# A change to a kernel

A Trainium2 kernel in Tile for eight cores. Each change is traced through the code before it is run; then its result is given, and at the end why.

## The inputs

From the reference program:

~~~python
D_MODEL = 1024
BATCH = 1
SEQ = 512
DEPTH = 2
CTX_LEN = 256
GRID_W = 64
N_EVEN = (DEPTH + 1) // 2
N_ODD = DEPTH // 2
EPS = 1e-6
M_HEADS = 4
M_HEAD_DIM = D_MODEL // M_HEADS
M_WIDTH = M_HEADS * M_HEAD_DIM
M_CHUNK = 128
M_CONV = 3
P_WINDOWS = (2, 4, 8, 16)
P_GROUPS = len(P_WINDOWS)
P_GROUP_DIM = D_MODEL // P_GROUPS
P_WIDTH = P_GROUPS * P_GROUP_DIM
AB_WIDTH = M_WIDTH + P_WIDTH
N_GATE = 4 * M_HEADS
GATE_OFF = 5 * M_WIDTH + 2 * P_WIDTH
AB_IN = GATE_OFF + N_GATE
A_HEADS = 16
A_KV_HEADS = 4
A_GROUP = A_HEADS // A_KV_HEADS
A_HEAD_DIM = D_MODEL // A_HEADS
A_WIDTH = A_HEADS * A_HEAD_DIM
A_KV_WIDTH = A_KV_HEADS * A_HEAD_DIM
A_WINDOW = 128
A_BLOCK = 128
A_BAND = A_BLOCK + 2 * A_WINDOW
ROPE_BASE = 10000.0
C_IN = 2 * A_WIDTH + 2 * A_KV_WIDTH
kernel_name = 'hybrid_mlstm_pool_swa_diffusion_trunk'
f32 = jnp.float32
_drawn_inputs = setup_float32
def setup_float32(seed: int = 0) -> dict:
    key = jax.random.key(0)
    ks = jax.random.split(key, 20)
    nrm = lambda k, shape, s: jax.random.normal(k, shape, f32) * s
    kg = jax.random.split(ks[9], 2)
    i_bias = nrm(kg[0], (N_EVEN, 2, M_HEADS), 0.1)
    f_bias = jnp.linspace(3.0, 6.0, M_HEADS, dtype=f32) + nrm(kg[1], (N_EVEN, 2, M_HEADS), 0.1)
    return {
        'x': nrm(ks[0], (BATCH, SEQ, D_MODEL), 1.0),
        'c': nrm(ks[1], (BATCH, D_MODEL), 1.0),
        'ctx': nrm(ks[2], (BATCH, CTX_LEN, D_MODEL), 1.0),
        'c_ctx': nrm(ks[3], (D_MODEL,), 1.0),
        'w_mod': nrm(ks[4], (DEPTH, D_MODEL, 3 * D_MODEL), 0.5 * D_MODEL ** -0.5),
        'b_mod': nrm(ks[5], (DEPTH, 3 * D_MODEL), 0.01),
        'g_pre': 1.0 + nrm(ks[6], (DEPTH, D_MODEL), 0.02),
        'g_post': 1.0 + nrm(ks[7], (DEPTH, D_MODEL), 0.02),
        'ab_w_in': nrm(ks[8], (N_EVEN, D_MODEL, AB_IN), D_MODEL ** -0.5),
        'ab_b_gate': jnp.stack([i_bias, f_bias], axis=2).reshape(N_EVEN, N_GATE),
        'ab_conv': nrm(ks[10], (N_EVEN, M_CONV, 2 * M_WIDTH), M_CONV ** -0.5),
        'ab_mnorm': 1.0 + nrm(ks[11], (N_EVEN, M_WIDTH), 0.02),
        'ab_pool_w': nrm(ks[12], (N_EVEN, P_GROUPS, P_GROUP_DIM, P_GROUP_DIM), P_GROUP_DIM ** -0.5),
        'ab_pool_scale': 1.0 + nrm(ks[13], (N_EVEN, P_WIDTH), 0.02),
        'ab_w_out': nrm(ks[14], (N_EVEN, AB_WIDTH, D_MODEL), AB_WIDTH ** -0.5),
        'c_w_in': nrm(ks[15], (N_ODD, D_MODEL, C_IN), D_MODEL ** -0.5),
        'c_sink': nrm(ks[16], (N_ODD, A_HEADS), 1.0),
        'c_w_out': nrm(ks[17], (N_ODD, A_WIDTH, D_MODEL), A_WIDTH ** -0.5),
    }
def setup_float32(seed=0):
    import zlib
    import numpy as np
    out = dict(_drawn_inputs(seed))
    spreads = {}
    factors = {'g_pre': 3.705, 'g_post': 7.055, 'ab_mnorm': 22.064, 'ab_pool_scale': 8.0, 'c_sink': 64.0}
    for name, (base, spread) in spreads.items():
        noise = np.random.default_rng([zlib.crc32(name.encode()), seed]).standard_normal(out[name].shape)
        drawn = base * np.exp(spread * noise) if base else spread * noise
        out[name] = __import__('jax').numpy.asarray(drawn.astype(out[name].dtype))
    for name, factor in factors.items():
        out[name] = (out[name] * factor).astype(out[name].dtype)
    return out
def setup_inputs():
    return {k: jnp.asarray(v).astype(jnp.bfloat16) for k, v in setup_float32(0).items()}
~~~

## The kernel

This version passes the check below. Parts that the changes do not touch are left out, as marked.

~~~python
from contextlib import ExitStack
import numpy as np
import ml_dtypes
import concourse.bass as bass
from concourse import mybir
from concourse.replica_groups import (
    PhysicalAddress,
    get_dma_mask_from_physical,
    logical_to_physical_core_id,
)
BF = mybir.dt.bfloat16
HF = mybir.dt.float16
F32 = mybir.dt.float32
AF = mybir.ActivationFunctionType
OP = mybir.AluOpType
ET = mybir.EngineType
AX = mybir.AxisListType
# ... lines 18 to 31 left out
def _tables():
    ta = np.zeros((8, 128, 160), np.float32)
    tg = np.zeros((8, 128, 1024), np.float32)
    tm = np.zeros((8, 128, 768), np.float32)
    tf = np.zeros((8, 128, 192), np.float32)
    for r in range(8):
# ... lines 38 to 46 left out
        for tap in range(3):
            src = (2 - 2 * hf, 1, 2 * hf)[tap]
            for a in range(2):
                for j in range(2):
                    ta[r, src * 16 + a * 8 + h * 2 + j, 144 + tap * 4 + a * 2 + j] = 1
# ... lines 52 to 71 left out
        for blk in range(2):
            for q in range(32):
                tq = (_qa(r), _qb(r))[blk] + q
                row = np.zeros(384)
                for R in range(8):
                    for i in range(32):
                        own = (_qa(R), _qb(R))[blk] + i
                        if abs(own - tq) > 128:
                            row[R * 32 + i] = -BIG
                        if R < 4:
                            oth = (_qa(R), _qb(R))[1 - blk] + i
                            if abs(oth - tq) > 128:
                                row[256 + R * 32 + i] = -BIG
                for i4 in range(4):
                    tm[r, i4 * 32 + q, blk * 384:(blk + 1) * 384] = row
        inv = 10000.0 ** (-np.arange(16) / 16.0)
        for blk in range(2):
            for q in range(32):
                tq = (_qa(r), _qb(r))[blk] + q
                ang = np.concatenate([(tq // 64) * inv, (tq % 64) * inv])
                c, s = np.cos(ang), np.sin(ang)
                for d in range(64):
                    sg = -s[d // 2] if d % 2 == 0 else s[d // 2]
                    for two in range(2):
                        tf[r, two * 64 + d, blk * 32 + q] = c[d // 2]
                        tf[r, two * 64 + d, 64 + blk * 32 + q] = sg
# ... lines 98 to 106 left out
    return ta.astype(f16), tg.astype(f16), tm.astype(bf16), tf
def _static():
    ident = np.eye(128)
# ... lines 110 to 112 left out
    sb = np.concatenate([ident, swap], 1).astype(np.float16)
    i = np.arange(128)
    le = (i[:, None] <= i[None, :]).astype(np.float32)
    ge = le.T.copy()
# ... lines 117 to 122 left out
    sf = np.concatenate(
        [ident, ident[::-1], le, ge, (1 - le) * BIG, (1 - ge) * BIG, sel, pair], 1
    ).astype(bf16)
    return sb, sf
def _peer(arm, r):
    pa = arm.pa
    log = arm.logical - arm.logical % 8 + r
    phys = logical_to_physical_core_id(log % 128, pa.node_id)
    q = PhysicalAddress.from_phys(phys, node_id=pa.node_id)
    mask = get_dma_mask_from_physical(pa.phys, q.phys)
    return dict(pid=q.pnc, routing_id=q.rid, dma_engine_mask=mask)
def _engines(arm, r):
    log = arm.logical - arm.logical % 8 + r
    phys = logical_to_physical_core_id(log % 128, arm.pa.node_id)
    q = PhysicalAddress.from_phys(phys, node_id=arm.pa.node_id)
    return bin(get_dma_mask_from_physical(q.phys, arm.pa.phys)).count("1")
def kernel(tc, ins, outs):
    nc = tc.nc
    V, A, T, S, Pl = nc.vector, nc.scalar, nc.tensor, nc.sync, nc.gpsimd
    SYNC = mybir.DependencyInfo(mybir.DependencyClass.Sync, mybir.DependencyReason.DATA)
    def after(inst, other):
        tc.add_manual_dep(inst.ins, other.ins.name, SYNC, reason="throttle")
# ... lines 145 to 152 left out
    NLE, EXPS = "natural_log_exp_and_others", "exp_and_others"
    with (
        tc.sbuf_pool(name="sb", bufs=1) as sb,
        tc.sbuf_pool(name="wk", bufs=2) as wk,
        tc.tile_pool(name="dr", bufs=1, space=bass.MemoryType.DRAM) as dr,
        tc.manual_schedule(engines={ET.SP, ET.Activation, ET.PE}),
        ExitStack() as phase,
    ):
        ps = phase.enter_context(tc.psum_pool(name="ps", bufs=4))
        ps2 = phase.enter_context(tc.psum_pool(name="ps2", bufs=2))
        def pst():
            return ps.tile([128, 512], F32, name="ps1", tag="ps1")
        def psh():
            return ps.tile([128, 1024], HF, name="ps1b", tag="ps1")
        def pst2():
            return ps2.tile([128, 2, 512], F32, name="psd", tag="psd")
        wz = sb.tile([128, 512], BF, name="wz")
        V.memset(wz[:], 0.0)
        def warm(n):
            pw = pst()
            for _ in range(n):
                T.matmul(pw[:], lhsT=wz[:, 0:128], rhs=wz[:], start=True, stop=True)
        WM = ins["w_mod"].rearrange("l (k p) c -> l p k c", p=128)
        wmods = [sb.tile([128, 8, 384], BF, name="wmod0", tag="wmod")]
        vrc = sb.tile([16, 128], BF, name="vrc")
        vrm = sb.tile([80, 128], BF, name="vrm")
        vrv = sb.tile([48, 128], BF, name="vrv")
        sbt = sb.tile([128, 1280], HF, name="sbt")
        S.dma_start(out=vrc[0:8, :], in_=ins["c"][0].rearrange("(k p) -> k p", p=128))
        A.dma_start(out=vrc[8:16, :], in_=ins["c_ctx"].rearrange("(k p) -> k p", p=128))
        S.dma_start(out=sbt[:, 0:256], in_=SBt[:, 0:256])
        S.dma_start(out=wmods[0][:], in_=WM[0])
        A.preload_act_table_set(NLE)
        A.dma_start(out=vrm[0:48, :], in_=ins["b_mod"].rearrange("l (k p) -> (l k) p", p=128))
        A.dma_start(out=vrm[48:64, :], in_=ins["g_pre"].rearrange("l (k p) -> (l k) p", p=128))
# ... lines 188 to 192 left out
        x16 = sb.tile([128, 8, 1024], BF, name="x16", tag="x16")
        xt = x16[:, 0:4, :]
        xn = x16[:, 4:8, :].bitcast(HF)
        X, C = ins["x"][0], ins["ctx"][0]
        S.dma_start(out=xt[:, 1, :], in_=X[bass.ds(128 + 128 * hf, 128), :])
        S.dma_start(out=xt[:, 2, :], in_=X[bass.ds(384 * hf, 128), :])
# ... lines 199 to 201 left out
        S.dma_start(out=xt[8:16, 3, :], in_=X[bass.ds(256 - 8 * hf, 8), :])
        S.dma_start(out=xt[:, 0, :], in_=C[bass.ds(128 * hf, 128), :])
        A.dma_start(out=vrv[:], in_=ins["ab_conv"][0].rearrange("t (c p) -> (t c) p", p=128))
        brow = sb.tile([1, 16], BF, name="brow")
        A.dma_start(out=brow[:], in_=ins["ab_b_gate"][:, :])
        tf = sb.tile([128, 192], F32, name="tf")
        Wi = ins["ab_w_in"][0].rearrange("(k p) c -> p k c", p=128)
        wv = sb.tile([128, 8, 272], BF, name="wv", tag="wv")
        wkk = sb.tile([128, 8, 256], BF, name="wkk", tag="wkk")
        wq = sb.tile([128, 8, 256], BF, name="wq", tag="wq")
        w16 = sb.tile([128, 8, 1024], BF, name="w16", tag="w16")
# ... lines 213 to 218 left out
        sf = sb.tile([128, 1024], F32, name="sf")
        sfb = sb.tile([128, 1024], BF, name="sfb", tag="PX")
        S.dma_start(out=sfb[:], in_=SFt[:])
        Pl.tensor_copy(sf[:], sfb[:])
        identf, Jf, LE, GE = (sf[:, i * 128:(i + 1) * 128] for i in range(4))
        maskX, maskY = sf[:, 512:640], sf[:, 640:768]
        Gm = sb.tile([128, 1024], HF, name="Gm")
        poolw = sb.tile([128, 2, 256], BF, name="poolw")
        rowv = sb.tile([1, 512], BF, name="rowv")
        woA = sb.tile([128, 8, 1024], BF, name="woA", tag="woA")
        woB = sb.tile([128, 8, 1024], BF, name="woB", tag="woB")
        WO = ins["ab_w_out"][0].rearrange("(k p) c -> p k c", p=128)
        CW = ins["c_w_in"][0].rearrange("(k p) c -> p k c", p=128)
        CO = ins["c_w_out"][0].rearrange("(gp two i d) c -> two d gp i c", gp=2, two=2, i=4)
        cwkv = sb.tile([128, 8, 512], BF, name="cwkv")
        tm = sb.tile([128, 768], BF, name="tm")
        sinkr = sb.tile([4, 4], BF, name="sinkr")
        ident = sbt[:, 0:128]
        swap = sbt[:, 128:256]
# ... lines 238 to 241 left out
        ones_b = sb.tile([128, 128], BF, name="ones_b")
# ... lines 243 to 245 left out
        def rsqrt(out, ss, n, p):
            A.activation(out, ss, AF.Ln, scale=1.0 / n, bias=epsc[0:p, :])
            A.activation(out, out, AF.Exp, scale=-0.5)
        warm(7)
        pcs_ = pst()
        T.matmul(pcs_[:, 0:16], lhsT=vrc[:], rhs=ident[0:16, 0:16], start=True, stop=True)
        e16 = sb.tile([128, 16], F32, name="e16")
        A.activation(e16[:], pcs_[:, 0:16], AF.Exp, scale=-1.0)
        V.tensor_scalar(e16[:], e16[:], 1.0, None, OP.add)
        V.reciprocal(e16[:], e16[:])
        cs = sb.tile([128, 8, 2], HF, name="cs")
        V.tensor_tensor(cs[:].rearrange("p k j -> p j k"), pcs_[:, 0:16].rearrange("p (j k) -> p j k", j=2),
                        e16[:].rearrange("p (j k) -> p j k", j=2), OP.mult)
        trig = []
        def mod_send(l):
            pm = pst()
# ... lines 262 to 274 left out
        def mod_finish(l, ev):
            md = sb.tile([128, 24, 2], F32, name=f"md{l}")
            V.tensor_tensor(
                md[:], ev[:].rearrange("p r (c j) -> p (r c) j", j=2),
                bmod[:, l, :].rearrange("p (c o) -> p c o", o=1).broadcast_to([128, 24, 2]), OP.add,
            )
            gs = sb.tile([128, 2, 8], F32, name=f"gs{l}")
            for j in range(2):
                V.scalar_tensor_tensor(gs[:, j, :], md[:, 8:16, j], 1.0, gpre[:, l * 8:(l + 1) * 8], OP.add, OP.mult)
# ... lines 284 to 286 left out
        pvt = pst()
        T.matmul(pvt[:, 0:64], lhsT=vrm[0:64, :], rhs=ident[0:64, 0:64], start=True, stop=True)
        vc = sb.tile([128, 64], F32, name="vc")
        A.copy(vc[:], pvt[:, 0:64])
        bmod = vc[:, 0:48].rearrange("p (l c) -> p l c", l=2)
        gpre = vc[:, 48:64]
        warm(6)
# ... lines 294 to 298 left out
        junk = sb.tile([128, 1024], BF, name="junk")
        junk2 = sb.tile([128, 1024], BF, name="junk2", tag="PY")
# ... lines 301 to 303 left out
        for t, p, eng in TT:
            if eng == 0:
                A.activation(junk[0:p, :], xt[0:p, t, :], AF.Square, accum_out=ss[0:p, t:t + 1])
            else:
                V.scalar_tensor_tensor(junk2[0:p, :], xt[0:p, t, :], 1.0, xt[0:p, t, :], OP.mult, OP.mult,
                                       accum_out=ss[0:p, t:t + 1])
            rsqrt(rs0[0:p, t:t + 1], ss[0:p, t:t + 1], 1024, p)
            V.tensor_scalar(xn[0:p, t, :], xt[0:p, t, :], rs0[0:p, t:t + 1], None, OP.mult)
            for k in range(8):
                dst = pT[k // 4][:, k % 4, :]
                if t < 3:
                    T.transpose(dst[:, OFF[t]:OFF[t] + 128], xn[:, t, k * 128:(k + 1) * 128], perm)
                else:
                    T.transpose(dst[:, 0:288].rearrange("p (a b) -> p a b", b=144)[:, :, 0:8],
                                xn[0:16, 3, k * 128:(k + 1) * 128], permh)
        pvt = pst()
        T.matmul(pvt[:, 64:76], lhsT=vrv[:], rhs=tb[0:48, 144:156], start=True, stop=True)
        cvw = sb.tile([128, 12], F32, name="cvw")
        A.copy(cvw[:], pvt[:, 64:76])
        md0, gs0 = mod_finish(0, ev0)
        KO = (0, 1, 6, 2, 3, 7, 4, 5)
        for k in KO:
            src = pT[k // 4][:, k % 4, :]
            for j, (lo, hi) in enumerate(((144, 408), (0, 136))):
                if k < 6:
                    V.tensor_scalar(hxT[:, k, lo:hi], src[:, lo:hi], gs0[:, j, k:k + 1], md0[:, k, j:j + 1], OP.mult, OP.add)
                else:
                    A.activation(hxT[:, k, lo:hi], src[:, lo:hi], AF.Identity, scale=gs0[:, j, k:k + 1], bias=md0[:, k, j:j + 1])
# ... lines 332 to 340 left out
        def conv(pp, dst, ci, j):
            wp, wm, wn = (cvw[:, tap * 4 + ci * 2 + j:tap * 4 + ci * 2 + j + 1] for tap in range(3))
            y1 = wk.tile([128, 400], F32, name="cy1", tag="cy1")
            A.activation(y1[:], pp[:, 1:401], AF.Identity, scale=wm)
            V.scalar_tensor_tensor(y1[:], pp[:, 0:400], wp, y1[:], OP.mult, OP.add)
            V.scalar_tensor_tensor(dst[:, j, 0:128], pp[:, 2:130], wn, y1[:, 0:128], OP.mult, OP.add)
            return V.scalar_tensor_tensor(dst[:, j, 128:384], pp[:, 146:402], wn, y1[:, 144:400], OP.mult, OP.add)
        warm(3)
        pvs = {t: pst() for t in (1, 2, 0)}
        for t in (1, 2, 0):
            for k in KO:
                T.matmul(pvs[t][:, 0:272], lhsT=hxT[:, k, OFF[t]:OFF[t] + 128], rhs=wv[:, k, :], start=k == 0, stop=k == 5)
            T.matmul(pvs[t][:, 256:272], lhsT=ones_b[0:1, :], rhs=brow[:], start=False, stop=True, skip_group_check=True)
            V.tensor_copy(g16[:, t, :], pvs[t][:, 256:272])
            A.copy(vown[:, t, 0:256], pvs[t][:, 0:256])
        gsel = sb.tile([128, 3, 4, 16], F32, name="gsel")
        g4 = sb.tile([128, 3, 4], F32, name="g4")
        V.tensor_tensor(
            gsel[:],
            g16[:].rearrange("p t (o c) -> p t o c", o=1).broadcast_to([128, 3, 4, 16]),
            tf[:, 128:192].rearrange("p (o f c) -> p o f c", o=1, f=4).broadcast_to([128, 3, 4, 16]),
            OP.mult,
        )
        V.tensor_reduce(g4[:], gsel[:], axis=AX.X, op=OP.add)
# ... lines 365 to 367 left out
        V.scalar_tensor_tensor(fab[:], g4v[:, :, :, 1], -1.0, g4v[:, :, :, 1], OP.mult, OP.min)
        A.activation(fab[:], fab[:], AF.Exp)
        A.activation(fab[:], fab[:], AF.Ln, bias=1.0)
# ... lines 371 to 385 left out
        wmods.append(sb.tile([128, 8, 384], BF, name="wmod1", tag="wmod"))
# ... lines 387 to 389 left out
        xres = sb.tile([96, 1024], BF, name="xres", tag="wv")
        qa = ((pid + 4) % 8) * 32
        S.dma_start(out=xres[0:32, :], in_=X[bass.ds(qa, 32), :])
        S.dma_start(out=xres[32:48, :], in_=C[bass.ds(pid * 16, 16), :])
        S.dma_start(out=xres[48:80, :], in_=X[bass.ds(256 + pid * 32, 32), :])
        S.dma_start(out=xres[80:96, :], in_=C[bass.ds(128 + pid * 16, 16), :])
        gp_ = sb.tile([128, 3, 2, 2], F32, name="gp")
# ... lines 397 to 406 left out
        for j in range(2):
            pk_ = pst()
# ... lines 409 to 416 left out
        Pl.memset(sbt[:, 256:1280], 0.0)
        for m in range(2):
            for o in range(2):
                for e in range(2):
                    c0 = 256 + m * 512 + (o * 2 + e) * 128 + o * 64
                    Pl.tensor_copy(sbt[e * 64:e * 64 + 64, c0:c0 + 64],
                                   sbt[e * 64:e * 64 + 64, m * 128 + e * 64:m * 128 + e * 64 + 64])
        S.dma_start(out=sinkr[:], in_=ins["c_sink"][0].rearrange("(g i) -> g i", i=4))
        S.dma_start(out=tm[:], in_=core_rows(TM))
        cwz = sb.tile([128, 8, 1024], BF, name="cwz", tag="x16")
        S.dma_start(out=cwkv[:], in_=CW[:, :, 1024:1536])
        for i in range(4):
            S.dma_start(out=cwz[:, 2 * i:2 * i + 2, :], in_=CW[:, 2 * i:2 * i + 2, 1536:2560])
        A.preload_act_table_set(EXPS)
        def q_half(j):
            pq_ = pst()
# ... lines 433 to 437 left out
        def ug_tile(t):
            pp = pst()
            for k in range(8):
                T.matmul(pp[:, 0:256], lhsT=hxT[:, k, OFF[t]:OFF[t] + 128], rhs=wug[:, k, :], start=k == 0, stop=k == 7)
            A.copy(ugo[:, t, :], pp[:, 0:256])
# ... lines 443 to 461 left out
        for d in range(2):
            V.tensor_tensor_scan(off[:, d, :], ones_f[:, 0:6], arr[:, 1, d, :], 0.0, OP.mult, OP.add)
        V.tensor_tensor(off[:], off[:], arr[:, 1], OP.subtract)
        pc = pst()
        offv = off[:].rearrange("p d c -> p (d c)")
        for g, mat in enumerate((LE, GE)):
            T.matmul(pc[:, g * 12:(g + 1) * 12], lhsT=mat, rhs=lf, start=True, stop=False)
            T.matmul(pc[:, g * 12:(g + 1) * 12], lhsT=ones_f[:], rhs=offv, start=False, stop=True)
        ug_tile(2)
        pp = pst()
# ... lines 472 to 476 left out
        A.copy(ugh[:], pp[0:16, 0:256])
# ... lines 478 to 489 left out
        V.tensor_tensor(ac[:], am[:, 0], am[:, 1], OP.add)
        pr = pst()
        T.matmul(pr[0:12, 0:128], lhsT=am[:, 0].rearrange("p d c -> p (d c)"), rhs=identf, start=True, stop=False)
        T.matmul(pr[0:12, 0:128], lhsT=am[:, 1].rearrange("p d c -> p (d c)"), rhs=Jf, start=False, stop=True)
        prow = pst()
        T.matmul(prow[:], lhsT=ones_b[0:1, :], rhs=rowv[:], start=True, stop=True)
        wrow = sb.tile([128, 512], F32, name="wrow")
        A.activation(wrow[:, 0:256], prow[:, 0:256], AF.Copy, scale=0.25)
        A.activation(wrow[:, 256:512], prow[:, 256:512], AF.Copy, scale=0.5)
        pooled = sb.tile([128, 2, 384], HF, name="pooled")
        for j in range(2):
            pp = pst()
            js = slice(j * 128, (j + 1) * 128)
# ... lines 503 to 507 left out
            A.copy(pooled[:, j, :], pp[:, 0:384])
# ... lines 509 to 512 left out
        pr2 = pst()
        T.matmul(pr2[0:1, 0:12], lhsT=R1[:, 127:128], rhs=identf[0:12, 0:12], start=True, stop=True)
# ... lines 515 to 518 left out
        def send_tile(t, msg, c0, eng):
            pt = psh()
            for f in range(2):
                T.transpose(pt[:, f * 128:(f + 1) * 128], yb[:, t, c0 + f * 128:c0 + (f + 1) * 128], perm)
            msgv = msg[:].rearrange("p s (f c) -> p s f c", c=48)
            if t == 0:
                o_ap = msgv[:, :, :, 32:48].rearrange("p s f c -> p f s c")
                i_ap = pt[:, 0:256].rearrange("p (f s c) -> p f s c", f=2, s=8)
            else:
                o_ap = msgv[:, (t - 1) * 4:t * 4, :, 0:32].rearrange("p s f c -> p f s c")
                i_ap = pt[:, 0:256].rearrange("p (f s c) -> p f s c", f=2, s=4)
            (V.tensor_copy if eng == 0 else A.copy)(o_ap, i_ap)
        def pg_tile(t):
            pp = pst()
            for k in range(8):
                T.matmul(pp[:, 0:256], lhsT=hxT[:, k, OFF[t]:OFF[t] + 128], rhs=wpg[:, k, :], start=k == 0, stop=k == 7)
            th = wk.tile([128, 256], F32, name="th", tag="th")
            A.activation(th[:], pp[:, 0:256], AF.Tanh, scale=0.5)
            V.scalar_tensor_tensor(th[:], th[:], 1.0, pp[:, 0:256], OP.add, OP.mult)
            Pl.tensor_tensor(spg[:, t, :], th[:], wrow[:, 256:512], OP.mult)
        def mix_tile(t):
            pm = pst()
            for j in range(2):
                T.matmul(pm[:, 0:256], lhsT=pooled[:, j, t * 128:(t + 1) * 128], rhs=poolw[:, j, :], start=j == 0, stop=j == 1)
            V.tensor_tensor(yb[:, t, 256:512], pm[:, 0:256], spg[:, t, :], OP.mult)
# ... lines 544 to 550 left out
        pr3 = pst()
# ... lines 552 to 559 left out
        mcol = pst()
        for d in range(2):
            for t in range(3):
                row = d * 6 + OWNPOS[d][t]
                T.matmul(Mb[:, d, t * 128:(t + 1) * 128],
                         lhsT=identf[0:12, row:row + 1].broadcast_to([12, 128]),
                         rhs=M[:, d, :], start=True, stop=True)
            T.matmul(mcol[:, d * 12:(d + 1) * 12], lhsT=M[:, d, :], rhs=identf[0:12, 0:12], start=True, stop=True)
# ... lines 568 to 571 left out
        for d in range(2):
            for t in range(3):
                pos = OWNPOS[d][t]
                V.tensor_tensor(fl[:, t, d:d + 1], Bc[:, d, pos:pos + 1],
                                mcol[:, d * 12 + d * 6 + pos:d * 12 + d * 6 + pos + 1], OP.add)
        A.activation(fl[:], fl[:], AF.Exp, scale=-1.0)
# ... lines 578 to 583 left out
        for i, t in enumerate((1, 2, 0)):
            V.scalar_tensor_tensor(dX[:, i, :], Mb[:, 0, t * 128:(t + 1) * 128], acol(0, OWNPOS[0][t]), maskX,
                                   OP.subtract, OP.add)
        for i, t in enumerate((2, 1, 0)):
            V.scalar_tensor_tensor(dY[:, i, :], Mb[:, 1, t * 128:(t + 1) * 128], acol(1, OWNPOS[1][t]), maskY,
                                   OP.subtract, OP.add)
        A.activation(WX[:, 0:1152].rearrange("p (b c) -> p b c", c=384)[:, :, 0:128], dX[:], AF.Exp, scale=-1.0)
        A.activation(WY[:, 128:1280].rearrange("p (b c) -> p b c", c=384)[:, :, 0:128], dY[:], AF.Exp, scale=-1.0)
        def wexp(W, o, d, pos, lo, hi):
            A.activation(W[:, o:o + hi - lo], Mb[:, d, lo:hi], AF.Exp, scale=-1.0, bias=acol(d, pos))
# ... lines 594 to 603 left out
        def a2a(dst, src):
            with tc.collective(replica_groups=G8, shared_outs=[dst[:]], sems=1) as cc:
                (rs,) = cc.sems
                inc = cc.remote_dma_broadcast_einops(dst[:], src[:], remote_sem=rs, rearrange="R P S F -> S P R F")
                trig.append(cc.last_trigger)
                cc.wait_inc(rs, inc, acquire=[dst[:]])
# ... lines 610 to 612 left out
        ogt = sb.tile([128, 3, 256], F32, name="ogt", tag="ogt")
        szw = sb.tile([128, 3, 256], F32, name="szw", tag="szw")
        def oz_tile(t):
            pp = pst()
            for k in range(8):
                T.matmul(pp[:], lhsT=hxT[:, k, OFF[t]:OFF[t] + 128], rhs=woz[:, k, :], start=k == 0, stop=k == 7)
            A.activation(ogt[:, t, :], pp[:, 0:256], AF.Tanh, scale=0.5)
            th = wk.tile([128, 256], F32, name="th", tag="th")
            A.activation(th[:], pp[:, 256:512], AF.Tanh, scale=0.5)
            V.scalar_tensor_tensor(th[:], th[:], 1.0, pp[:, 256:512], OP.add, OP.mult)
            Pl.tensor_tensor(szw[:, t, :], th[:], wrow[:, 0:256], OP.mult)
        PX = sb.tile([128, 1792], HF, name="PX", tag="PX")
        PY = sb.tile([128, 1280], HF, name="PY", tag="PY")
        ISC = 1.0 / 16.0
        def score(src, t, lo):
            sp = pst()
            for j in range(2):
                T.matmul(sp[:, lo:384], lhsT=src[:, j, t * 128:(t + 1) * 128], rhs=qT[:, j, lo:384], start=j == 0, stop=j == 1)
            return sp
        def pmul(Pb, W, o, sp, lo, hi):
            V.scalar_tensor_tensor(Pb[:, o:o + hi - lo], sp[:, lo:hi], ISC, W[:, o:o + hi - lo], OP.mult, OP.mult)
        oz_tile(0)
        sp = score(kT, 0, 0)
        pmul(PX, WX, 768, sp, 0, 384)
        pmul(PY, WY, 896, sp, 0, 384)
        sp = score(kT, 1, 128)
        pmul(PX, WX, 0, sp, 128, 384)
        pmul(PY, WY, 512, sp, 128, 256)
        oz_tile(1)
        sp = score(kT, 2, 128)
        pmul(PX, WX, 384, sp, 256, 384)
        pmul(PY, WY, 0, sp, 128, 384)
        sp = score(kP, 0, 0)
        pmul(PX, WX, 1152, sp, 0, 384)
        pmul(PY, WY, 256, sp, 128, 384)
        oz_tile(2)
        A.preload_act_table_set(NLE)
        sp = score(kP, 1, 128)
        pmul(PX, WX, 1536, sp, 128, 384)
        sp = score(kP, 2, 128)
        pmul(PX, WX, 512, sp, 128, 384)
# ... lines 654 to 662 left out
        }
        ev1 = mod_send(1)
        den = pst()
        accs = []
        for t in range(3):
            pa = pst()
            for d, (Bk, Pb) in enumerate(((XB, PX), (YB, PY))):
                n = len(Bk[t])
                for i, (o, vv, vt) in enumerate(Bk[t]):
                    T.matmul(den[:, t * 2 + d:t * 2 + d + 1], lhsT=Pb[:, o:o + 128], rhs=vv[:, vt, 256:257], start=i == 0, stop=i == n - 1)
                for i, (o, vv, vt) in enumerate(Bk[t]):
                    T.matmul(pa[:, d * 256:d * 256 + 256], lhsT=Pb[:, o:o + 128], rhs=vv[:, vt, 0:256], start=i == 0, stop=i == n - 1)
            accs.append(pa)
        nd = sb.tile([128, 3, 2], F32, name="nd")
        denv = den[:, 0:6].rearrange("p (t d) -> p t d", d=2)
        V.scalar_tensor_tensor(nd[:], denv, -1.0, fl[:], OP.mult, OP.max)
        V.tensor_tensor(nd[:], denv, nd[:], OP.max)
        V.reciprocal(nd[:], nd[:])
        s1 = sb.tile([128, 2, 3], F32, name="s1")
        hA = sb.tile([128, 3, 256], F32, name="hA", tag="wq")
        for t in range(3):
            A.activation(hA[:, t, :], accs[t][:, 0:256], AF.Copy, scale=nd[:, t, 0:1])
        for t in range(3):
            V.scalar_tensor_tensor(hA[:, t, :], accs[t][:, 256:512], nd[:, t, 1:2], hA[:, t, :], OP.mult, OP.add)
            V.scalar_tensor_tensor(hA[:, t, :], ogt[:, t, :], 1.0, hA[:, t, :], OP.add, OP.mult)
            A.activation(junk[:, 0:256], hA[:, t, :], AF.Square, accum_out=s1[:, 0, t:t + 1])
        rsqrt(s1[:, 1, :], s1[:, 0, :], 1024, 128)
        for t in range(3):
            V.scalar_tensor_tensor(yb[:, t, 0:256], hA[:, t, :], s1[:, 1, t:t + 1], szw[:, t, :], OP.mult, OP.mult)
            send_tile(t, msgM, 0, 0)
        a2a(rcvM, msgM)
        pvt2 = pst()
        T.matmul(pvt2[:, 0:16], lhsT=vrm[64:80, :], rhs=ident[64:80, 64:80], start=True, stop=True)
        gpost = sb.tile([128, 16], F32, name="gpost")
        A.copy(gpost[:], pvt2[:, 0:16])
        md1, gs1 = mod_finish(1, ev1)
        SEGS = ((0, 32, 0), (32, 48, 1), (48, 80, 0), (80, 96, 1))
        def spread(name, col):
            out = sb.tile([128, 8, 96], HF, name=name)
            ov = out[:].rearrange("p k (s c) -> p k s c", s=2)
            for j in range(2):
                src = col(j).rearrange("p (k o u) -> p k o u", o=1, u=1)
                lo, hi = ((0, 32), (32, 48))[j]
                Pl.tensor_copy(ov[:, :, :, lo:hi], src.broadcast_to([128, 8, 2, hi - lo]))
            return out
        gcol0 = sb.tile([128, 2, 8], F32, name="gcol0")
        for j in range(2):
            V.tensor_tensor(gcol0[:, j, :], md0[:, 16:24, j], gpost[:, 0:8], OP.mult)
        ggB = spread("ggB", lambda j: gcol0[:, j, :])
        gsB = spread("gsB", lambda j: gs1[:, j, :])
        shB = spread("shB", lambda j: md1[:, 0:8, j])
        xresT = sb.tile([128, 8, 96], HF, name="xresT")
        px = pst2()
        for k in range(8):
            T.matmul(px[:, k // 4, (k % 4) * 96:(k % 4 + 1) * 96], lhsT=xres[:, k * 128:(k + 1) * 128],
                     rhs=ident[0:96, 0:96], start=True, stop=True)
        A.copy(xresT[:].rearrange("p (a k) c -> p a k c", a=2), px[:, :, 0:384].rearrange("p a (k c) -> p a k c", k=4))
        po = pst2()
        def out_proj(rcv, w, first):
            for ct in range(8):
                for i in range(8):
                    hh_, f = i // 2, i % 2
                    T.matmul(po[:, ct // 4, (ct % 4) * 96:(ct % 4 + 1) * 96],
                             lhsT=w[:, i, ct * 128:(ct + 1) * 128],
                             rhs=rcv[:, 2 * hh_:2 * hh_ + 2, f * 48:(f + 1) * 48],
# ... lines 728 to 734 stand in the diff
        for i in range(4):
            g_q = S.dma_start(out=cwq[:, 2 * i:2 * i + 2, :], in_=CW[:, 2 * i:2 * i + 2, 0:1024])
            if i == 0:
                after(g_q, trig[-1])
        sq = sb.tile([128, 8, 96], BF, name="sq")
        t1 = sb.tile([128, 8, 96], HF, name="t1")
        x1 = sb.tile([128, 8, 96], HF, name="x1")
        zg = sb.tile([128, 8, 96], HF, name="zg")
        h1 = sb.tile([128, 8, 96], HF, name="h1")
        rB = sb.tile([128, 2, 96], HF, name="rB")
        lnt = sb.tile([128, 96], F32, name="lnt")
        def half(t, a):
            return t[:, a * 4:a * 4 + 4, :]
        def bck(row):
            return row.rearrange("p (o c) -> p o c", o=1).broadcast_to([128, 4, 96])
        def tok_rstd(dst):
            pss = pst()
            for k in range(8):
                T.matmul(pss[:, 0:96], lhsT=ones_b[:], rhs=sq[:, k, :], start=k == 0, stop=k == 7)
            A.activation(lnt[:], pss[:, 0:96], AF.Ln, scale=1.0 / 1024, bias=epsc[:])
            A.activation(dst, lnt[:], AF.Exp, scale=-0.5)
        for a in range(2):
            pv_ = po[:, a, 0:384].rearrange("p (k c) -> p k c", k=4)
            A.activation(half(sq, a), pv_, AF.Square)
            V.tensor_tensor(half(t1, a), pv_, half(ggB, a), OP.mult)
        tok_rstd(rB[:, 0, :])
        warm(7)
        for a in range(2):
            V.tensor_tensor(half(t1, a), half(t1, a), bck(rB[:, 0, :]), OP.mult)
            V.tensor_tensor(half(x1, a), half(t1, a), half(xresT, a), OP.add)
            A.activation(half(sq, a), half(x1, a), AF.Square)
        for a in range(2):
# ... lines 767 to 772 stand in the diff
                w_ = hi - lo
                V.tensor_tensor(
                    half(h1, a)[:, :, o:o + 2 * w_].rearrange("p k (s c) -> p k s c", s=2),
                    half(zg, a).rearrange("p k (s c) -> p k s c", s=2)[:, :, :, lo:hi],
                    half(shB, a).rearrange("p k (s c) -> p k s c", s=2)[:, :, :, lo:hi], OP.add)
        A.preload_act_table_set(EXPS)
        x1ab = sb.tile([128, 8, 64], HF, name="x1ab")
        Pl.tensor_copy(x1ab[:].rearrange("p k (s c) -> p k s c", s=2),
                       x1[:].rearrange("p k (s c) -> p k s c", s=2)[:, :, :, 0:32])
        cosT, sinT = tf[:, 0:64], tf[:, 64:128]
        def bc(t, n):
            return t.rearrange("p (o c) -> p o c", o=1).broadcast_to([128, n, 64])
        pk = pst()
        for j in range(2):
# ... lines 787 to 809 stand in the diff
        k2 = sb.tile([128, 2, 64], F32, name="k2")
# ... lines 811 to 819 stand in the diff
            T.matmul(pvv[0:96, 0:256], lhsT=h1[:, k, :], rhs=cwkv[:, k, 256:512], start=k == 0, stop=k == 7)
        V.tensor_copy(vb[:], pvv[0:96, 0:256])
        kA = sb.tile([128, 8, 2, 96], HF, name="kA", tag="PX")
        vD = dr.tile([3, 8, 32, 256], HF, name="vD")
        with tc.collective(replica_groups=G8, shared_outs=[kA[:], vD[:]], sems=2) as cc:
            inc = cc.remote_dma_broadcast_einops(kA[:], kb[:], remote_sem=cc.sems[0], repeat="R P j c -> S P R j c")
            inc2 = cc.remote_dma_broadcast_einops(vD[:], vb[:], remote_sem=cc.sems[1], repeat="R (k i) f -> S k R i f", sizes={"k": 3})
            cc.wait_inc(cc.sems[0], inc, acquire=[kA[:]])
            cc.wait_inc(cc.sems[1], inc2, acquire=[vD[:]])
        vt = sb.tile([128, 6, 256], HF, name="vt", tag="yb")
        vt_dma = S.dma_start(out=vt[:], in_=vD[:].rearrange("k (t r) i f -> (r i) (k t) f", t=2))
        cwo = sb.tile([128, 8, 1024], BF, name="cwo", tag="woB")
        for two in range(2):
            for gp in range(2):
# ... lines 834 to 960 stand in the diff
        V.tensor_copy(fa[:, 0, :], fin[:])
        with tc.collective(replica_groups=G8, shared_outs=[fa[:]], sems=1, alternate_barrier_sems=True) as cc:
            (rs,) = cc.sems
            for arm in tc.SwitchCoreId([ET.Pool]):
                r = arm.logical % 8
                if r:
                    cc.remote_dma(fa[:, r, :], fin[:], remote_sem=rs, **_peer(arm, 0))
                else:
                    cc.wait_entry_barrier(synchronizes=[fa[:]])
                    inc = 0
                    for q in range(1, 8):
                        inc += _engines(arm, q)
                    cc.wait_inc(rs, inc, acquire=[fa[:]])
        O = outs[0][0]
        for n in range(2):
            fs = slice(n * 512, (n + 1) * 512)
            q0 = n * 64
            e1, e2 = (S, A) if n == 0 else (A, S)
            e1.dma_start(out=O[256:512, fs].rearrange("(r p) d -> p r d", p=32), in_=fa[q0 + 32:q0 + 64, :, :])
            e2.dma_start(out=O[128:256, fs].rearrange("(r p) d -> p r d", p=32), in_=fa[q0:q0 + 32, 0:4, :])
            e2.dma_start(out=O[0:128, fs].rearrange("(r p) d -> p r d", p=32), in_=fa[q0:q0 + 32, 4:8, :])
~~~

## The check

Each version is built for the chip and then run in the instruction-level simulator with its race detector on. The run must end, and the outputs must be finite and agree with the reference within bounds. A version can fail by a data race, a semaphore race, a deadlock, NaN or inf, wrong values, a read of memory that it has not written, or a refusal by the build. The simulator fills memory that was never written with NaN and refuses most reads of bytes that still belong to an earlier tile. Tile gives a tile its slot at its first write; tiles of one tag take their slots in the order in which the code first writes them, while other ready work may be reordered; a deadlock over slots is found when the kernel is built.

## Change 1, to the kernel above

~~~diff
--- before.py
+++ after.py
@@ -728,7 +728,24 @@
                              start=first and ct % 4 == 0 and i == 0, stop=not first and i == 7,
                              skip_group_check=True)
         out_proj(rcvP, woB, True)
-        warm(8)
+        psk = pst()
+        T.matmul(psk[0:4, 0:4], lhsT=sinkr[:], rhs=ident[0:4, 0:4], start=True, stop=True)
+        skT = sb.tile([4, 4], F32, name="skT")
+        A.copy(skT[:], psk[0:4, 0:4])
+        gcol1 = sb.tile([128, 8], F32, name="gcol1")
+        V.tensor_tensor(gcol1[:], md1[:, 16:24, 0], gpost[:, 8:16], OP.mult)
+        gg1 = sb.tile([128, 512], F32, name="gg1", tag="ogt")
+        xr1 = sb.tile([128, 512], F32, name="xr1", tag="szw")
+        pgx = pst()
+        for k in range(8):
+            hp = slice((k // 4) * 64, (k // 4) * 64 + 64)
+            cs_ = slice((k % 4) * 128, (k % 4 + 1) * 128)
+            T.matmul(pgx[hp, cs_], lhsT=gcol1[:, k:k + 1].broadcast_to([128, 64]), rhs=identf, start=True, stop=True)
+        psk2 = pst()
+        T.matmul(psk2[:, 0:4], lhsT=sf[0:4, 768:896], rhs=skT[:], start=True, stop=True)
+        A.copy(gg1[:], pgx[:])
+        skc = sb.tile([128, 4], BF, name="skc")
+        A.copy(skc[:], psk2[:, 0:4])
         out_proj(rcvM, woA, False)
         warm(4)
         cwq = sb.tile([128, 8, 1024], BF, name="cwq", tag="w16")
@@ -767,6 +784,7 @@
             V.tensor_tensor(half(zg, a), half(x1, a), half(gsB, a), OP.mult)
         tok_rstd(rB[:, 1, :])
         warm(6)
+        pgx = pst()
         for a in range(2):
             V.tensor_tensor(half(zg, a), half(zg, a), bck(rB[:, 1, :]), OP.mult)
             for lo, hi, o in ((0, 32, 0), (32, 48, 64)):
@@ -787,23 +805,20 @@
             for k in range(8):
                 T.matmul(pk[:, j * 96:(j + 1) * 96], lhsT=cwkv[:, k, j * 128:j * 128 + 128], rhs=h1[:, k, :],
                          start=k == 0, stop=k == 7)
+        for k in range(8):
+            hp = slice((k // 4) * 64, (k // 4) * 64 + 64)
+            T.matmul(pgx[hp, (k % 4) * 128:(k % 4 + 1) * 128], lhsT=x1ab[:, k, :], rhs=ident, start=True, stop=True)
         kb = sb.tile([128, 2, 96], HF, name="kb")
         A.copy(kb[:], pk[:, 0:192].rearrange("p (j c) -> p j c", j=2))
+        A.copy(xr1[:], pgx[:])
         def proj8(dst, w, lo=0, hi=8):
             for j in range(lo, hi):
                 for k in range(8):
                     T.matmul(dst[:, j * 64:(j + 1) * 64], lhsT=w[:, k, j * 128:(j + 1) * 128],
                              rhs=h1[:, k, 0:64], start=k == 0, stop=k == 7)
-        def shuffle(dst, mat, src):
-            dv = dst.rearrange("p (gp ih e c) -> p gp ih e c", gp=2, ih=2, e=2)
-            sv_ = src.rearrange("p (gp two ih) c -> p gp two ih c", gp=2, two=2)
-            for e in range(2):
-                for o in range(2):
-                    T.matmul(dv[:, :, :, e, :], lhsT=mat[:, (o * 2 + e) * 128:(o * 2 + e + 1) * 128],
-                             rhs=sv_[:, :, o, :, :], start=o == 0, stop=o == 1)
-        pq = pst()
-        proj8(pq, cwq, 0, 1)
         pks = pst()
+        pq0 = pst()
+        proj8(pq0, cwq, 0, 1)
         for j in range(2):
             T.matmul(pks[:, j * 64:(j + 1) * 64], lhsT=swap, rhs=kb[:, j, 0:64], start=True, stop=True)
         k1 = sb.tile([128, 2, 64], F32, name="k1")
@@ -811,9 +826,9 @@
         V.tensor_tensor(k1[:], kb[:, :, 0:64], bc(cosT, 2), OP.mult)
         V.tensor_tensor(k2[:], pks[:, 0:128].rearrange("p (j c) -> p j c", j=2), bc(sinT, 2), OP.mult)
         V.tensor_tensor(kb[:, :, 0:64], k1[:], k2[:], OP.add)
-        proj8(pq, cwq, 1, 8)
+        proj8(pq0, cwq, 1, 4)
         qb = sb.tile([128, 8, 64], HF, name="qb")
-        A.activation(qb[:], pq[:].rearrange("p (j c) -> p j c", j=8), AF.Copy, scale=0.125)
+        A.activation(qb[:, 0:4, :], pq0[:, 0:256].rearrange("p (j c) -> p j c", j=4), AF.Copy, scale=0.125)
         vb = sb.tile([96, 256], HF, name="vb")
         pvv = pst()
         for k in range(8):
@@ -834,127 +849,134 @@
                 g_o = S.dma_start(out=cwo[two * 64:two * 64 + 64, gp * 4:gp * 4 + 4, :], in_=CO[two, :, gp])
                 if two + gp == 0:
                     after(g_o, vt_dma)
-        pqi = pst()
-        shuffle(pqi[:], sbt[:, 256:768], qb[:])
-        pqs = pst()
-        shuffle(pqs[:], sbt[:, 768:1280], qb[:])
+        phase.close()
+        psp = phase.enter_context(tc.psum_pool(name="psp", bufs=2))
+        pss_ = phase.enter_context(tc.psum_pool(name="pss", bufs=1))
+        pms = phase.enter_context(tc.psum_pool(name="pms", bufs=2))
+        def ms():
+            return pms.tile([128, 512], F32, name="ms", tag="ms")
+        def shuffle(dst, mat, src, n):
+            dv = dst.rearrange("p (gp ih e c) -> p gp ih e c", gp=n, ih=2, e=2)
+            sv_ = src.rearrange("p (gp two ih) c -> p gp two ih c", gp=n, two=2)
+            for e in range(2):
+                for o in range(2):
+                    T.matmul(dv[:, :, :, e, :], lhsT=mat[:, (o * 2 + e) * 128:(o * 2 + e + 1) * 128],
+                             rhs=sv_[:, :, o, :, :], start=o == 0, stop=o == 1)
         q12 = sb.tile([128, 2, 8, 64], F32, name="q12", tag="WX")
-        q1, q2 = q12[:, 0], q12[:, 1]
         qr = sb.tile([128, 2, 2, 4, 32], HF, name="qr")
-        V.tensor_tensor(q1[:], pqi[:].rearrange("p (j c) -> p j c", j=8), bc(cosT, 8), OP.mult)
-        V.tensor_tensor(q2[:], pqs[:].rearrange("p (j c) -> p j c", j=8), bc(sinT, 8), OP.mult)
-        for gp in range(2):
-            V.tensor_tensor(qr[:, gp].rearrange("p b i q -> p i b q"),
-                            q1[:, gp * 4:gp * 4 + 4, :].rearrange("p i (b q) -> p i b q", b=2),
-                            q2[:, gp * 4:gp * 4 + 4, :].rearrange("p i (b q) -> p i b q", b=2), OP.add)
-        pz = pst()
-        proj8(pz, cwz)
+        def rope_q(gp):
+            gs_ = slice(gp * 4, gp * 4 + 4)
+            pqi, pqs = ms(), ms()
+            shuffle(pqi[:, 0:256], sbt[:, 256:768], qb[:, gs_, :], 1)
+            shuffle(pqs[:, 0:256], sbt[:, 768:1280], qb[:, gs_, :], 1)
+            q1, q2 = q12[:, 0, gs_, :], q12[:, 1, gs_, :]
+            V.tensor_tensor(q1, pqi[:, 0:256].rearrange("p (j c) -> p j c", j=4), bc(cosT, 4), OP.mult)
+            V.tensor_tensor(q2, pqs[:, 0:256].rearrange("p (j c) -> p j c", j=4), bc(sinT, 4), OP.mult)
+            V.tensor_tensor(qr[:, gp].rearrange("p b i q -> p i b q"), q1.rearrange("p i (b q) -> p i b q", b=2),
+                            q2.rearrange("p i (b q) -> p i b q", b=2), OP.add)
+        sm = sb.tile([128, 8], F32, name="sm")
+        nm = sb.tile([128, 8], F32, name="nm")
+        sps, Pts, PTs, oas = {}, {}, {}, {}
+        on = sb.tile([128, 8, 64], HF, name="on")
+        y1 = sb.tile([128, 2, 4, 64], HF, name="y1")
         zb = sb.tile([128, 8, 64], HF, name="zb")
         zz = sb.tile([128, 2, 512], F32, name="zz", tag="WY")
         zth, zt = zz[:, 0], zz[:, 1]
-        A.activation(zth, pz[:], AF.Tanh, scale=0.5)
-        V.scalar_tensor_tensor(zb[:].rearrange("p j c -> p (j c)"), zth, 1.0, pz[:], OP.add, OP.mult)
-        pzi = pst()
-        shuffle(pzi[:], sbt[:, 256:768], zb[:])
-        A.activation(zt, pzi[:], AF.Copy, scale=0.5)
-        psk = pst()
-        T.matmul(psk[0:4, 0:4], lhsT=sinkr[:], rhs=ident[0:4, 0:4], start=True, stop=True)
-        skT = sb.tile([4, 4], F32, name="skT")
-        A.copy(skT[:], psk[0:4, 0:4])
-        psk2 = pst()
-        T.matmul(psk2[:, 0:4], lhsT=sf[0:4, 768:896], rhs=skT[:], start=True, stop=True)
-        skc = sb.tile([128, 4], BF, name="skc")
-        A.copy(skc[:], psk2[:, 0:4])
-        gcol1 = sb.tile([128, 8], F32, name="gcol1")
-        V.tensor_tensor(gcol1[:], md1[:, 16:24, 0], gpost[:, 8:16], OP.mult)
-        gg1 = sb.tile([128, 512], F32, name="gg1", tag="ogt")
-        xr1 = sb.tile([128, 512], F32, name="xr1", tag="szw")
-        pgx = pst2()
-        for k in range(8):
-            hp = slice((k // 4) * 64, (k // 4) * 64 + 64)
-            cs_ = slice((k % 4) * 128, (k % 4 + 1) * 128)
-            T.matmul(pgx[hp, 0, cs_], lhsT=gcol1[:, k:k + 1].broadcast_to([128, 64]), rhs=identf, start=True, stop=True)
-            T.matmul(pgx[hp, 1, cs_], lhsT=x1ab[:, k, :], rhs=ident, start=True, stop=True)
-        A.copy(gg1[:], pgx[:, 0, :])
-        A.copy(xr1[:], pgx[:, 1, :])
-        phase.close()
-        with (
-            tc.psum_pool(name="pa", bufs=3) as pa_,
-            tc.psum_pool(name="pt", bufs=1) as pt_,
-        ):
-            sm = sb.tile([128, 8], F32, name="sm")
-            nm = sb.tile([128, 8], F32, name="nm")
-            oall = pt_.tile([128, 512], F32, name="oall")
-            sps, Pts, PTs = {}, {}, {}
-            def scores(n):
-                g, blk = n // 2, n % 2
-                gp, par = g // 2, g % 2
-                prt = slice(par * 64, par * 64 + 64)
-                sp = sps[n] = pa_.tile([128, 2, 512], F32, name="sp", tag="sp")
-                lq = qr[prt, gp, blk].rearrange("p i q -> p (i q)")
-                b0, b1 = sp[:, 0, :], sp[:, 1, :]
-                mk = tm[:, blk * 384:(blk + 1) * 384]
-                ks = kA[prt, :, gp, blk * 32:96].rearrange("p r (s c) -> p s r c", c=32)
-                if blk == 0:
-                    ks = ks[:, ::2]
-                T.matmul(b0.rearrange("p (s r c) -> p s r c", s=2, r=8), lhsT=lq, rhs=ks, start=True, stop=True)
-                T.matmul(b0[:, 0:256], lhsT=ident, rhs=mk[:, 0:256], start=False, stop=True, skip_group_check=True)
-                T.matmul(b1[:, 0:128], lhsT=lq, rhs=kA[prt, 0:4, gp, (1 - blk) * 32:(2 - blk) * 32], start=True, stop=False)
-                T.matmul(b1[:, 0:128], lhsT=ident, rhs=mk[:, 256:384], start=False, stop=True)
-                T.matmul(b1[:, 128:129], lhsT=ident, rhs=skc[:, g:g + 1], start=True, stop=True)
-                sv = sp[:].rearrange("p a b -> p (a b)")[:, 0:641]
-                V.tensor_reduce(nm[:, n:n + 1], sv, axis=AX.X, op=OP.max, negate=True)
-                Pt = Pts[n] = wk.tile([128, 642], HF, name="Pt", tag="Pt")
-                A.activation(Pt[:, 0:641], sv, AF.Exp, bias=nm[:, n:n + 1], accum_out=sm[:, n:n + 1])
-            def turn(n):
-                ptp = pt_.tile([128, 640], HF, name="ptp", tag="ptp")
-                for c in range(5):
-                    T.transpose(ptp[:, c * 128:(c + 1) * 128], Pts[n][:, c * 128:(c + 1) * 128], ident)
-                PT = PTs[n] = wk.tile([128, 640], HF, name="PT", tag="PT")
-                V.tensor_copy(PT[:], ptp[:])
-            def values(n):
-                g, blk = n // 2, n % 2
-                vts = [blk * 2, blk * 2 + 1, 4, 5, (1 - blk) * 2]
-                for c in range(5):
-                    T.matmul(oall[:, n * 64:(n + 1) * 64], lhsT=PTs[n][:, c * 128:(c + 1) * 128],
-                             rhs=vt[:, vts[c], g * 64:(g + 1) * 64], start=c == 0, stop=c == 4)
-            for n in range(3):
-                scores(n)
-            for n in range(8):
-                turn(n)
-                if n + 3 < 8:
-                    scores(n + 3)
-                values(n)
-            A.preload_act_table_set(NLE)
-            V.reciprocal(sm[:], sm[:])
-            on = sb.tile([128, 8, 64], HF, name="on")
-            V.tensor_tensor(on[:], oall[:].rearrange("p (n d) -> p n d", n=8),
-                            sm[:].rearrange("p (n o) -> p n o", o=1).broadcast_to([128, 8, 64]), OP.mult)
-        ps = phase.enter_context(tc.psum_pool(name="ps", bufs=4))
-        poT = ps.tile([128, 1024], HF, name="ps1b", tag="ps1")
-        for g in range(4):
-            for blk in range(2):
-                c0 = ((g // 2) * 2 + blk) * 128
-                T.transpose(poT[(g % 2) * 64:(g % 2) * 64 + 64, c0:c0 + 128], on[:, g * 2 + blk, :], ident)
-        y1 = sb.tile([128, 2, 4, 64], HF, name="y1")
-        for gp in range(2):
+        def scores(n):
+            g, blk = n // 2, n % 2
+            gp, par = g // 2, g % 2
+            prt = slice(par * 64, par * 64 + 64)
+            sp = sps[n] = psp.tile([128, 2, 512], F32, name="sp", tag="sp")
+            lq = qr[prt, gp, blk].rearrange("p i q -> p (i q)")
+            b0, b1 = sp[:, 0, :], sp[:, 1, :]
+            mk = tm[:, blk * 384:(blk + 1) * 384]
+            ks = kA[prt, :, gp, blk * 32:96].rearrange("p r (s c) -> p s r c", c=32)
+            if blk == 0:
+                ks = ks[:, ::2]
+            T.matmul(b0.rearrange("p (s r c) -> p s r c", s=2, r=8), lhsT=lq, rhs=ks, start=True, stop=True)
+            T.matmul(b0[:, 0:256], lhsT=ident, rhs=mk[:, 0:256], start=False, stop=True, skip_group_check=True)
+            T.matmul(b1[:, 0:128], lhsT=lq, rhs=kA[prt, 0:4, gp, (1 - blk) * 32:(2 - blk) * 32], start=True, stop=False)
+            T.matmul(b1[:, 0:128], lhsT=ident, rhs=mk[:, 256:384], start=False, stop=True)
+            T.matmul(b1[:, 128:129], lhsT=ident, rhs=skc[:, g:g + 1], start=True, stop=True)
+            sv = sp[:].rearrange("p a b -> p (a b)")[:, 0:641]
+            V.tensor_reduce(nm[:, n:n + 1], sv, axis=AX.X, op=OP.max, negate=True)
+            Pt = Pts[n] = wk.tile([128, 642], HF, name="Pt", tag="Pt")
+            A.activation(Pt[:, 0:641], sv, AF.Exp, bias=nm[:, n:n + 1], accum_out=sm[:, n:n + 1])
+        def turn(n):
+            ptp = pss_.tile([128, 1024], HF, name="ptp", tag="ptp")
+            for c in range(5):
+                T.transpose(ptp[:, c * 128:(c + 1) * 128], Pts[n][:, c * 128:(c + 1) * 128], ident)
+            PT = PTs[n] = wk.tile([128, 640], HF, name="PT", tag="PT")
+            (A.copy if n % 2 else V.tensor_copy)(PT[:], ptp[:, 0:640])
+        def values(n):
+            g, blk = n // 2, n % 2
+            if n % 4 == 0:
+                oas[n // 4] = pss_.tile([128, 512], F32, name="oa", tag="oa")
+            oa = oas[n // 4]
+            vts = [blk * 2, blk * 2 + 1, 4, 5, (1 - blk) * 2]
+            for c in range(5):
+                T.matmul(oa[:, (n % 4) * 64:(n % 4 + 1) * 64], lhsT=PTs[n][:, c * 128:(c + 1) * 128],
+                         rhs=vt[:, vts[c], g * 64:(g + 1) * 64], start=c == 0, stop=c == 4)
+        def norm_o(gp):
+            s4 = slice(gp * 4, gp * 4 + 4)
+            V.reciprocal(sm[:, s4], sm[:, s4])
+            V.tensor_tensor(on[:, s4, :], oas[gp][:, 0:256].rearrange("p (n d) -> p n d", n=4),
+                            sm[:, s4].rearrange("p (n o) -> p n o", o=1).broadcast_to([128, 4, 64]), OP.mult)
+        def turn_o(gp):
+            poT = pss_.tile([128, 1024], HF, name="ptp", tag="ptp")
+            for n in range(4):
+                T.transpose(poT[(n // 2) * 64:(n // 2) * 64 + 64, (n % 2) * 128:(n % 2 + 1) * 128], on[:, gp * 4 + n, :], ident)
             V.tensor_tensor(
                 y1[:, gp].rearrange("p i (b q) -> p i b q", b=2),
-                poT[:, gp * 256:(gp + 1) * 256].rearrange("p (b i q) -> p i b q", b=2, i=4),
+                poT[:, 0:256].rearrange("p (b i q) -> p i b q", b=2, i=4),
                 zt[:, gp * 256:(gp + 1) * 256].rearrange("p (i b q) -> p i b q", i=4, b=2), OP.mult)
+        rope_q(0)
+        pq1 = ms()
+        proj8(pq1, cwq, 4, 8)
+        A.activation(qb[:, 4:8, :], pq1[:, 0:256].rearrange("p (j c) -> p j c", j=4), AF.Copy, scale=0.125)
+        scores(0)
+        scores(1)
+        rope_q(1)
+        pz = ms()
+        proj8(pz, cwz, 0, 3)
+        for n in range(8):
+            turn(n)
+            if n + 2 < 8:
+                scores(n + 2)
+            if n == 0:
+                proj8(pz, cwz, 3, 6)
+            elif n == 1:
+                proj8(pz, cwz, 6, 8)
+                A.activation(zth, pz[:], AF.Tanh, scale=0.5)
+                V.scalar_tensor_tensor(zb[:].rearrange("p j c -> p (j c)"), zth, 1.0, pz[:], OP.add, OP.mult)
+            elif n == 3:
+                pzi = ms()
+                shuffle(pzi[:], sbt[:, 256:768], zb[:], 2)
+                A.activation(zt, pzi[:], AF.Copy, scale=0.5)
+            elif n == 5:
+                turn_o(0)
+            values(n)
+            if n == 3:
+                norm_o(0)
+        A.preload_act_table_set(NLE)
+        norm_o(1)
+        pf = ms()
         fa = sb.tile([128, 8, 512], BF, name="fa", tag="woA")
         Pl.memset(fa[:], 0.0)
-        pf = pst()
-        for j in range(8):
-            for n in range(2):
-                T.matmul(pf[n * 64:n * 64 + 64, :], lhsT=y1[:, j // 4, j % 4, :], rhs=cwo[:, j, n * 512:(n + 1) * 512],
-                         start=j == 0, stop=j == 7)
+        def out1(gp):
+            for j in range(4 * gp, 4 * gp + 4):
+                for n in range(2):
+                    T.matmul(pf[n * 64:n * 64 + 64, :], lhsT=y1[:, j // 4, j % 4, :], rhs=cwo[:, j, n * 512:(n + 1) * 512],
+                             start=j == 0, stop=j == 7)
+        out1(0)
+        turn_o(1)
+        out1(1)
         fin = sb.tile([128, 512], BF, name="fin")
         s2 = sb.tile([128, 2], F32, name="s2")
         tf0 = sb.tile([128, 512], F32, name="tf0", tag="wkk")
         A.activation(junk[:, 0:512], pf[:], AF.Square, accum_out=s2[:, 0:1])
         V.tensor_tensor(tf0[:], pf[:], gg1[:], OP.mult)
-        pss = pst()
+        pss = ms()
         T.matmul(pss[:, 0:1], lhsT=sf[:, 896:1024], rhs=s2[:, 0:1], start=True, stop=True)
         rsqrt(s2[:, 1:2], pss[:, 0:1], 1024, 128)
         V.scalar_tensor_tensor(fin[:], tf0[:], s2[:, 1:2], xr1[:], OP.mult, OP.add)
~~~

### Trace

1. The diff in order.
 - Hunk 1: `warm(8)` goes. The sink work (`psk`, `skT`, `psk2`, `skc`) and `gcol1`, `gg1` (tag "ogt") move up between the two `out_proj` calls. `pgx` is now a one-bank `pst()`, and `xr1` (tag "szw") is declared but not written yet.
 - Hunk 2: a second `pgx = pst()` is declared before the `zg` loop.
 - Hunk 3: eight `x1ab` matmuls fill that `pgx`, and `A.copy(xr1[:], pgx[:])` drains it. The old `shuffle` goes. `pq` becomes `pq0`, and `pks` is declared before it.
 - Hunk 4: `proj8(pq0, cwq, 1, 4)` covers only half the queries, into `qb[:, 0:4, :]`.
 - Hunk 5: `phase.close()` moves up. Pools `psp`, `pss`, `pms` replace `pa`, `pt` and the reopened `ps`. Rope, scores, values, normalisation and output projection are split by `gp`, and the z-projection is interleaved with the score loop.

2. Hunk 1, writers before readers.
 - `sinkr` is loaded by a DMA much earlier, and `skT` is written by `A.copy(skT[:], psk[0:4, 0:4])` ahead of the `psk2` matmul.
 - `gcol1` needs `md1` and `gpost`, both produced before `out_proj`.
 - `gg1` takes the slot of `ogt`, whose last reader is the `hA` multiply on Vector. `xr1` takes that of `szw`, last read by the `yb[:, t, 0:256]` product. Both feed `send_tile` and `a2a(rcvM, msgM)`, which stand earlier and wait for nothing new.
 - In `pgx`, k = 0 writes partitions 0:64, columns 0:128; k = 3 writes 0:64, 384:512; k = 7 writes 64:128, 384:512. All of `pgx[:]` is covered. Each matmul is a group of its own, so a `start=True` that clears the bank's bits harms no open sum: the Trainium skill's PSUM page says that only bits are cleared, not data.

3. Hunks 2 and 3, slots of tag "ps1" (4 slots). Can the early `pgx = pst()` block a slot? A slot is given at first write, so the order on PE is `pk`, `pgx`, `pq0`, `pks`, then `pvv`. `pvv` needs `pk`'s slot, and `pk`'s reader `A.copy(kb[:], ...)` stands before the `xr1` copy. That copy needs only the `x1ab` matmuls, which precede `proj8(pq0, cwq, 0, 1)`. No cycle. `x1ab` is written by `Pl.tensor_copy` from the finished `x1` and does not depend on the k/v collective.

4. Hunks 3 and 4, the `pq0` columns. The function says `T.matmul(dst[:, j * 64:(j + 1) * 64], ...)` for `j in range(lo, hi)`. The first call has j = 0: columns 0:64. The second has j = 1, 2, 3: 64:128, 128:192, 192:256. The reader takes `pq0[:, 0:256]`, four blocks of 64. Writer and reader match, and `qb[:, 0:4, :]` is complete.

5. Hunk 5, banks. `psp` holds 2 tiles of `[128, 2, 512]` F32, so 4 banks. `pss` holds tags "ptp" and "oa", 1 bank each, so 2. `pms` has 2. The total is 8 of 8, and the old pools were closed first (4 + 4). `ptp` as `[128, 1024]` HF is 2048 bytes, exactly one bank. This fits.

6. `rope_q(0)`: the first "ms" tile is `pqi`, the second `pqs`. `shuffle(..., 1)` has dst columns 0:256 = 1 × 2 × 2 × 64, and the source is four blocks = 1 × 2 × 2. The e, o loops open and finish one group after another in the bank. Both tiles are written at columns 0:256 and read at columns 0:256. Columns 256:512 are neither written nor read. Clean.

7. The next lines are
 `pq1 = ms()`
 `proj8(pq1, cwq, 4, 8)`
 `A.activation(qb[:, 4:8, :], pq1[:, 0:256].rearrange("p (j c) -> p j c", j=4), AF.Copy, scale=0.125)`.
 Does the destination column restart at zero for the second half? `proj8` indexes `dst` by j itself, not by `j - lo`. With lo = 4, hi = 8 the four trips include:
 - j = 4: columns 256:320.
 - j = 5: 320:384.
 - j = 7: 448:512.
 The matmuls therefore fill `pq1[:, 256:512]`. The activation reads `pq1[:, 0:256]`. The two ranges share no byte, and no other line writes `pq1`.

8. What the read finds. "ms" has two slots: tile 1 is `pqi`, tile 2 `pqs`, and tile 3 is `pq1`, which takes over whichever of them is released. Both of those wrote columns 0:256 of their bank, and `pq1` never rewrites them. The bytes read by the activation thus still belong to an earlier tile, `pqi` or `pqs`. Could a `start=True` of `proj8` count as writing the low half? The PSUM page of the Trainium skill says that the whole bank's has_written bits are cleared and the unwritten bytes keep their old data, so it does not. If that half of the bank had not been written at all, it would be NaN. Either way this is a read of bytes that `pq1` never wrote, on every core and every schedule.

9. Does the build find a slot cycle before the simulator gets there? Walking PE order in the tail:
 - "ms": `pqi`, `pqs`, `pq1`, `pqi`, `pqs`, `pz`, `pzi`, `pf`, `pss`. `pq1` waits for the Vector product of `pqi`; the second `pqi`, `pqs` wait for reads of the tiles two back; `pz` waits for the second `pqi`'s product. `pz` is held from before the loop to n = 1, but no other "ms" tile is first written in that span.
 - "sp": `scores(2)` waits for the Exp of `scores(0)`. `Pt` 2 waits for `turn(0)`, which is issued before `scores(2)`.
 - "ptp": `turn(1)` waits for the copy into `PT` 0. At n = 5, `turn_o(0)` follows `turn(5)` and waits for the Activation copy of that tile, which is queued behind Exps whose matmuls are already issued.
 - "PT": the copy at n waits for `values(n - 2)`, already issued.
 - "oa": the second tile is first written at `values(4)`, and `norm_o(0)` stands after `values(3)`.
 No wait points forward on PE or Activation. No deadlock appears.

10. Remaining values.
 - `norm_o(0)` inverts `sm[:, 0:4]`; the Exps for n = 4, 5 write columns 4 and 5, so the columns are disjoint.
 - `oas[gp][:, 0:256]` is filled by n % 4 = 0 to 3.
 - `turn_o` with n = 0..3 writes partitions 0:64 or 64:128, columns 0:128 or 128:256, and `poT[:, 0:256]` reads just these.
 - `out1(0)` runs j = 0..3 and `out1(1)` j = 4..7. The two n groups lie on partitions 0:64 and 64:128, so on different quadrants, where `first_mm` clears do not meet. `turn_o(1)` between them uses another bank.
 - `proj8(pz, ...)` runs j = 0..7 over all 512 columns, and `pz[:]` reads them all: there the j indexing matches.
 These close.

11. Weighing. The pools, slots and order of the tail hold, and operand dtypes and engines follow the hardware rules as far as the printed lines show, so the build should finish. The one certain fault is step 7: `proj8(pq1, cwq, 4, 8)` fills columns 256:512 while `A.activation` reads 0:256. It is met shortly after `rope_q(0)`, before any score is formed. A wrong-value comparison would come only later, since the simulator refuses a read of an earlier tile's bytes first. The forecast is a failing read of bytes never written in that tile.

Verdict before the run: it reads memory that it has not written, or goes out of bounds (chance of passing: 3 in 100).

### Result

The version read memory that it had not written, or went out of bounds.

~~~text
concourse.bass_interp.WorkerFailure: Worker process crashed during simulation: 1 (exit code 1), 2 (exit code 1), 3 (exit code 1), 4 (exit code 1), 5 (exit code 1), 6 (exit code 1), 7 (exit code 1), 8 (exit code 1)
Worker 1 raised RuntimeError: Attempt to read data for psum tensor ms_4348 (id: 74) accessed memory that's potentially conflicting with
- ms_4335 (line 857, id: 72)
(The other workers' errors are in this exception's `raised`, and on stderr.)
~~~

## Trying a fix

Step 7 found this fault. ms_4348 is `pq1`, and ms_4335, made at line 857 in `ms()`, is the first `pqi`, whose slot it takes. The repair must read `pq1[:, 256:512]`, which `proj8(pq1, cwq, 4, 8)` writes. `pq0` and `pz` have no such slip.

~~~diff
--- before.py
+++ after.py
@@ -934,5 +934,5 @@
         pq1 = ms()
         proj8(pq1, cwq, 4, 8)
-        A.activation(qb[:, 4:8, :], pq1[:, 0:256].rearrange("p (j c) -> p j c", j=4), AF.Copy, scale=0.125)
+        A.activation(qb[:, 4:8, :], pq1[:, 256:512].rearrange("p (j c) -> p j c", j=4), AF.Copy, scale=0.125)
         scores(0)
         scores(1)
~~~

The activation now reads the four 64-column blocks that j = 4 to 7 write, so `qb[:, 4:8, :]` receives the second half of the queries. No tile, bank or wait changes, and the tail keeps its 8 banks. The remaining risk is a fault later in the tail that the stop hid, in the interleaved scores, `turn_o` or `out1`. Recounted ranges and slot orders there agree, so a pass is likely. Chance of passing: 92 in 100.

The patched version passed the check.

The run confirms that with the read moved to `pq1[:, 256:512]` the whole check passes; the patched version was not run on a chip. The patch cures the fault and gives up no part of the change. The try says "The repair must read `pq1[:, 256:512]`"; that is one cure but not the only one, since writing the four blocks to columns 0:256 of `pq1` would serve the unchanged read as well.

## Why change 1 failed

The deciding rule is the check's: bytes that an earlier tile wrote and a tile has not written since it took its slot still belong to the earlier tile, and most reads of them, this activation's among them, are refused. Before the change `proj8(pq, cwq, 1, 8)` completed all eight blocks of one tile and the activation read `pq[:]`, so the absolute index j could not miss the reader's columns.

A chip would be harmed (not run): the Trainium skill's PSUM page says that a `first_mm` matmul clears bits and leaves unwritten bytes with their old data. `qb[:, 4:8, :]` would hold scaled rope intermediates of the first half instead of query blocks 4 to 7, and the second half of the heads would be wrong without an error.

The trace in hindsight. The forecast was right. Step 7 decided it with the trips of `proj8`, and step 8 drew the earlier-tile read from the two slots of "ms"; the message bears both out.

The failing run got through the build and into the simulator, and the patched version passed. For the check, this settles the slots and banks of steps 5 and 9 and the ranges of step 10.

To carry over. When a tile is split into halves filled by a helper that indexes its destination by the absolute loop variable, compute the columns of the second call and compare them with the reader's slice.
